# A change to a kernel

A Trainium2 kernel in Tile. Each change is traced through the code before it is run; then its result is given, and at the end why.

## The inputs

From the reference program:

~~~python
D_MODEL = 1024
BATCH = 1
SEQ = 256
DEPTH = 2
EPS = 1e-6
HEAD_DIM = 64
ATTN_Q_HEADS = 8
ATTN_KV_HEADS = 2
ATTN_GROUP = ATTN_Q_HEADS // ATTN_KV_HEADS
ATTN_WIDTH = ATTN_Q_HEADS * HEAD_DIM
KV_WIDTH = ATTN_KV_HEADS * HEAD_DIM
WINDOW = 128
ATTN_BLOCK = WINDOW
ROPE_THETA = 10000.0
SSM_HEADS = 8
SSM_HEAD_DIM = 64
SSM_WIDTH = SSM_HEADS * SSM_HEAD_DIM
SSM_GROUPS = 2
SSM_HEADS_PER_GROUP = SSM_HEADS // SSM_GROUPS
SSM_STATE = 128
CONV_WIDTH = 4
CONV_CH = SSM_WIDTH + 2 * SSM_GROUPS * SSM_STATE
CHUNK = 128
MIX_WIDTH = ATTN_WIDTH + SSM_WIDTH
IN_WIDTH = ATTN_WIDTH + 2 * KV_WIDTH + SSM_WIDTH + CONV_CH + SSM_HEADS
IN_SPLITS = [ATTN_WIDTH,
             ATTN_WIDTH + KV_WIDTH,
             ATTN_WIDTH + 2 * KV_WIDTH,
             ATTN_WIDTH + 2 * KV_WIDTH + SSM_WIDTH,
             ATTN_WIDTH + 2 * KV_WIDTH + SSM_WIDTH + CONV_CH]
FFN_DIM = 2816
N_EXPERTS = 8
TOP_K = 2
EXPERT_DIM = 3584
MOE_BLOCK = 256
N_DENSE = (DEPTH + 1) // 2
~~~

The reference program's inputs, by name, type and shape:

~~~text
x: float32 [1, 256, 1024]
c: float32 [1, 1024]
positions: int32 [1, 256]
ada_w: float32 [2, 1024, 6144]
ada_b: float32 [2, 6144]
norm_mix_g: float32 [2, 1024]
norm_ffn_g: float32 [2, 1024]
w_in: float32 [2, 1024, 2312]
w_out: float32 [2, 1024, 1024]
attn_sinks: float32 [2, 8]
conv_w: float32 [2, 4, 1024]
conv_b: float32 [2, 1024]
dt_bias: float32 [2, 8]
a_log: float32 [2, 8]
d_skip: float32 [2, 8]
ssm_norm_g: float32 [2, 512]
ffn_w_gate: float32 [1, 1024, 2816]
ffn_w_up: float32 [1, 1024, 2816]
ffn_w_down: float32 [1, 2816, 1024]
router_w: float32 [1, 1024, 8]
moe_w_gate: float32 [1, 8, 1024, 3584]
moe_w_up: float32 [1, 8, 1024, 3584]
moe_w_down: float32 [1, 8, 3584, 1024]
final_norm_g: float32 [1024]
~~~

## The kernel

This version passes the check below. Parts that the changes do not touch are left out, as marked.

~~~python
import numpy as np
from contextlib import ExitStack
import concourse.bass as bass
import concourse.tile as tile
from concourse import mybir
F32 = mybir.dt.float32
F32R = mybir.dt.float32r
I32 = mybir.dt.int32
U32 = mybir.dt.uint32
AF = mybir.ActivationFunctionType
OP = mybir.AluOpType
AX = mybir.AxisListType
P = 128
D = 1024
KT = D // P
T = 256
# ... lines 17 to 19 left out
FFN = 2816
# ... lines 21 to 29 left out
def two_pi_parts():
    left = 2.0 * np.pi
    parts = []
    for bits in (9, 11, 11):
# ... lines 34 to 36 left out
        parts.append(float(v))
        left -= v
    parts.append(float(np.float32(left)))
# ... lines 40 to 47 left out
    def hi(self, k, a=0, b=None):
# ... lines 49 to 51 left out
class Stream:
# ... lines 53 to 57 left out
        self.tiles = {}
# ... lines 59 to 70 left out
            t = self.raw_pool.tile([P, RAW], F32, name="raw")
# ... lines 72 to 76 left out
                self.nc.sync.dma_start(dst, src)
            self.tiles[self.loaded] = t
            self.loaded += 1
    def _split(self):
        if self.split_unit is None:
            j = self.split_to
            while j < len(self.units) and self.units[j]["kind"] != "w":
                j += 1
            if j >= self.loaded:
                return False
            self.split_unit, self.split_half = j, 0
            self.parts[j] = []
        nc, j = self.nc, self.split_unit
        u, t = self.units[j], self.tiles[j]
        h = u["n"] // 2
        a = h * self.split_half
        hi = self.split_pool.tile([P, RAW // 2], F32R, name="hi")
        lo = self.split_pool.tile([P, RAW // 2], F32R, name="lo")
        nc.scalar.activation(hi[:, :h], t[:, a:a + h], AF.Copy)
        nc.vector.tensor_tensor(lo[:, :h], t[:, a:a + h], hi[:, :h].bitcast(F32), op=OP.subtract)
        self.parts[j].append((hi, lo))
        self.split_half += 1
        self.split_count += 1
        if self.split_half == 2:
            self.split_unit, self.split_to = None, j + 1
            self.release(j)
        return True
    def prime(self, n=LOOK):
        while self.split_count < self.used_count + n and self._split():
            pass
    def take_cols(self, tag):
        parts = self.take(tag, 2).parts
        return [[[parts[n][i][:, k * 512:(k + 1) * 512] for i in range(2)] for k in range(2)] for n in range(2)]
    def take(self, tag, nk):
        j = self.next
        u = self.units[j]
        assert u["kind"] == "w" and u["tag"] == tag, (u["tag"], tag)
        self.next += 1
        while j not in self.parts or len(self.parts[j]) < 2:
            assert self._split()
        return Weight(self.parts.pop(j), nk, u["n"] // nk)
    def used(self):
        self.used_count += 1
        self.prime()
    def take_raw(self, tag):
        j = self.next
        u = self.units[j]
        assert u["kind"] == "raw" and u["tag"] == tag, (u["tag"], tag)
        self.next += 1
        return j, self.tiles[j]
    def release(self, j):
        self.done[j] = True
        self.pump()
def trunk(ctx, tc, x, c, positions, ada_w, ada_b, norm_mix_g, norm_ffn_g, w_in, w_out, attn_sinks,
          conv_w, conv_b, dt_bias, a_log, d_skip, ssm_norm_g, ffn_w_gate, ffn_w_up, ffn_w_down,
          router_w, moe_w_gate, moe_w_up, moe_w_down, final_norm_g, inv_freq, out, dbg=None):
    nc = tc.nc
    V, A, G, PE = nc.vector, nc.scalar, nc.gpsimd, nc.tensor
    const = ctx.enter_context(tc.tile_pool(name="const", bufs=1))
    raw_pool = ctx.enter_context(tc.tile_pool(name="raws", bufs=RAW_BUFS))
    split_pool = ctx.enter_context(tc.tile_pool(name="splits", bufs=SPLIT_BUFS))
    act = ctx.enter_context(tc.tile_pool(name="act", bufs=1))
    psum = ctx.enter_context(tc.tile_pool(name="psum", bufs=1, space=bass.MemoryType.PSUM))
    def ps(tag):
        return psum.tile([P, 512], F32, name="ps_" + tag, tag=tag, bufs={"w": 3, "m": 3, "d": 1, "a": 1}[tag])
    def bcast_rows(src, n, off=0):
        return bass.AP(tensor=src.tensor, offset=src.offset + off, ap=[[0, P], [1, n]])
    units = []
    def add_w(tag, loads, n):
        units.append(dict(kind="w", tag=tag, loads=loads, n=n))
    def add_cols(tag, w2d, c0, width):
        for kh in range(2):
            src = w2d[kh * 512:(kh + 1) * 512, c0:c0 + width].rearrange("(k p) f -> p k f", p=P)
            add_w(tag, [(0, 4 * width, src)], 4 * width)
    def add_rows(tag, w2d, r0, nrow):
        src = w2d[r0:r0 + nrow * P, :].rearrange("(k p) f -> p k f", p=P)
        add_w(tag, [(0, nrow * D, src)], nrow * D)
# ... lines 154 to 160 stand in the diff
            if width == 256:
                src = w_in[l, :, c0:c0 + width].rearrange("(k p) f -> p k f", p=P)
                out_.append(lambda s=src, t=tag: add_w((t, l), [(0, 8 * 256, s)], 8 * 256))
            else:
                for kh in range(2):
                    src = w_in[l, kh * 512:(kh + 1) * 512, c0:c0 + width].rearrange("(k p) f -> p k f", p=P)
                    out_.append(lambda s=src, t=tag, w=width: add_w((t, l), [(0, 4 * w, s)], 4 * w))
        return out_
    FCH = [(i * 512, min(512, FFN - i * 512)) for i in range((FFN + 511) // 512)]
    def ffn_units():
        out_ = []
        for ci, (c0, w) in enumerate(FCH):
            for half in range(0, w, 256):
                for wt, tag in ((ffn_w_gate[0], "g"), (ffn_w_up[0], "u")):
                    src = wt[:, c0 + half:c0 + half + 256].rearrange("(k p) f -> p k f", p=P)
                    out_.append(lambda s=src, t=tag: add_w((t, "ffn"), [(0, 2048, s)], 2048))
                src = ffn_w_down[0, c0 + half:c0 + half + 256, :].rearrange("(k p) f -> p k f", p=P)
                out_.append(lambda s=src: add_w(("d", "ffn"), [(0, 2048, s)], 2048))
        return out_
# ... lines 180 to 186 stand in the diff
    for k in range(KT):
        add_ada(0, 0, k)
    for f in win_units(0):
        f()
    for k in range(KT):
        add_ada(0, 1, k)
    for k2 in range(4):
        add_ada_half(0, 0, k2)
    wo_units(0)
    for k2 in range(4):
        add_ada_half(0, 1, k2)
    n_ffn = 3 * FFN // 256
    n_late = 3 * KT
    ada_at = [(i + 1) * n_late // n_ffn - i * n_late // n_ffn for i in range(n_ffn)]
    n = 0
    for i, f in enumerate(ffn_units()):
        f()
        for _ in range(ada_at[i]):
            add_ada(1, n // KT, n % KT)
            n += 1
    for f in win_units(1):
        f()
    wo_units(1)
    def add_down(e, ch):
        for hf in range(2):
            r0 = ch * 512 + hf * 256
            if (e, ch, hf) == (NE - 1, 6, 1):
                src = moe_w_down[0, e, r0:r0 + 256, :].rearrange("(k p) f -> p k f", p=P)
                add_w(("d", e), [(n * D, (n + 1) * D, src[:, :, n * 512:(n + 1) * 512]) for n in range(2)], 2048)
            else:
                add_rows(("d", e), moe_w_down[0, e], r0, 2)
    pend_d = None
    for e in range(NE):
        for ch in range(7):
            for wt, tag in ((moe_w_gate, "g"), (moe_w_up, "u")):
                add_cols((tag, e), wt[0, e], ch * 512, 512)
            if pend_d is not None:
                add_down(*pend_d)
            pend_d = (e, ch)
    add_down(*pend_d)
    S = Stream(nc, raw_pool, split_pool, units)
    xtok = act.tile([P, 2, D], F32, name="xtok", tag="A8")
    for b in range(2):
        nc.sync.dma_start(xtok[:, b, :], x[0, b * P:(b + 1) * P, :])
    rows1 = act.tile([P, P], F32, name="rows1", tag="sq", bufs=3)
    rows2 = act.tile([P, P], F32, name="rows2", tag="sq", bufs=3)
    o = 0
    col = {}
    for nm, t, n in (("nmg", norm_mix_g, 16), ("nfg", norm_ffn_g, 16), ("ng", ssm_norm_g, 8),
                     ("cb", conv_b, 16), ("cw", conv_w, 64), ("fg", final_norm_g, 8)):
        src = bass.AP(tensor=t.tensor, offset=t.offset, ap=[[P, n], [1, P]])
        nc.scalar.dma_start(rows1[o:o + n, :], src)
        col[nm] = o
        o += n
    nc.scalar.dma_start(rows2[0:8, :], bass.AP(tensor=c.tensor, offset=c.offset, ap=[[P, 8], [1, P]]))
    nc.scalar.dma_start(rows2[8:104, :], bass.AP(tensor=ada_b.tensor, offset=ada_b.offset, ap=[[P, 96], [1, P]]))
    S.pump()
    small = const.tile([P, 4, DEPTH * 8], F32)
    for i, t in enumerate((attn_sinks, dt_bias, a_log, d_skip)):
        nc.scalar.dma_start(small[:, i, :], bcast_rows(t, DEPTH * 8))
    sink_bc, dtb_bc, alog_bc, dsk_bc = (small[:, i, :] for i in range(4))
    pos_i = const.tile([P, 2], I32)
    nc.scalar.dma_start(pos_i, bass.AP(tensor=positions.tensor, offset=positions.offset, ap=[[1, P], [P, 2]]))
    ifr = const.tile([P, 32], F32)
    nc.scalar.dma_start(ifr, bcast_rows(inv_freq, 32))
    rw = const.tile([P, KT, NE], F32)
    nc.scalar.dma_start(rw, router_w[0].rearrange("(k p) e -> p k e", p=P))
    jp = const.tile([P, P], F32)
    G.iota(jp, pattern=[[1, P]], base=0, channel_multiplier=-1, allow_small_or_imprecise_dtypes=True)
    iota_t = const.tile([P, T], F32)
    G.iota(iota_t, pattern=[[1, T]], base=0, channel_multiplier=0, allow_small_or_imprecise_dtypes=True)
    ident = const.tile([P, P], F32)
    V.tensor_scalar(ident, jp, 0.0, None, op0=OP.is_equal)
    tri = const.tile([P, P], F32)
    V.tensor_scalar(tri, jp, 0.0, None, op0=OP.is_ge)
    before = const.tile([P, P], F32)
    V.tensor_scalar(before, jp, 0.0, None, op0=OP.is_gt)
# ... lines 264 to 287 left out
    V.tensor_scalar(half, half, 0.5, None, op0=OP.mult)
# ... lines 289 to 295 left out
    cth = act.tile([P, KT], F32, name="cth", tag="amp", bufs=2)
    A.activation(cth, ct, AF.Tanh)
    V.scalar_tensor_tensor(ct, cth, 1.0, ct, op0=OP.add, op1=OP.mult)
# ... lines 299 to 345 left out
    def ada_late(l, g, k):
        j, t = S.take_raw(("ada", l, g, k))
        if k == 0:
            ada_acc[g] = act.tile([P, 2048], F32, name="adacc", tag=("A8", "B8", "xbc")[g])
# ... lines 350 to 358 left out
    def ada_out(l, g, p):
        r = act.tile([P, 512], F32, name="adar", tag="adar")
        A.activation(r, p, AF.Copy)
# ... lines 362 to 367 left out
    def ada_half(l, part, k2):
# ... lines 369 to 379 left out
        if k2 == 3:
            r = act.tile([P, 512], F32, name="adar", tag="adar")
            A.activation(r, p, AF.Copy)
# ... lines 383 to 409 left out
    class Norm:
        def __init__(self):
            self.p = None
        def add(self, k):
            if self.p is None:
                self.p = ps("m")
            sq = act.tile([P, T], F32, name="sq", tag="sq", bufs=3)
            A.activation(sq, xT[:, k, :], AF.Square)
            i = k % 4
            PE.matmul(self.p[32 * i:32 * i + 32, 0:T], ones[:, 0:32], sq, start=(k < 4), stop=(k >= 4))
        def rstd(self):
            part = act.tile([P, T], F32, name="npart", tag="kT")
            A.activation(part, self.p[:, 0:T], AF.Copy)
# ... lines 423 to 432 left out
    def make_amp(l, which):
        amp = act.tile([P, KT], F32, name="amp", tag="amp", bufs=2)
# ... lines 435 to 437 left out
    def modulate(norm, l, which, amp):
        r = norm.rstd_bc()
        hi = act.tile([P, KT, T], F32R, name="act_hi", tag="act_hi")
        lo = act.tile([P, KT, T], F32R, name="act_lo", tag="act_lo")
        sh = mod(l, 3 * which)
        for k in range(KT):
            t = act.tile([P, T], F32, name="nt", tag="sq", bufs=3)
            V.scalar_tensor_tensor(t, xT[:, k, :], amp[:, k:k + 1], r, op0=OP.mult, op1=OP.mult)
            A.activation(hi[:, k, :], t, AF.Identity, bias=sh[:, k:k + 1])
            V.scalar_tensor_tensor(lo[:, k, :], t, sh[:, k:k + 1], hi[:, k, :].bitcast(F32), op0=OP.add, op1=OP.subtract)
        return hi, lo
    def mm3(o_, s_hi, s_lo, m_hi, m_lo, start, stop):
        PE.matmul(o_, s_hi, m_hi, start=start, stop=False, skip_group_check=True)
        PE.matmul(o_, s_hi, m_lo, start=False, stop=False, skip_group_check=True)
        PE.matmul(o_, s_lo, m_hi, start=False, stop=stop, skip_group_check=True)
    chains = []
    def spawn(gen):
        chains.append([gen, 0])
    def tick(n=1):
        for _ in range(n):
            for ch in list(chains):
                if ch[1] > 0:
                    ch[1] -= 1
                    continue
                try:
                    w_ = next(ch[0])
                    ch[1] = (w_ or 1) - 1
                except StopIteration:
                    chains.remove(ch)
    def drain():
        while chains:
            tick()
    def feat_tile(l, h, tag, width, extra):
        hi, lo = h
        b0, b1 = ps("w"), ps("w")
        bx = ps("m") if extra else None
        for kh in range(2):
            w = S.take((tag, l), 4)
            for hf in range(2):
                if extra:
                    for k in (2 * hf, 2 * hf + 1):
                        kk_ = kh * 4 + k
                        mm3(bx[0:8, 0:T], w.hi(k, 512, 520), w.lo(k, 512, 520), hi[:, kk_, :], lo[:, kk_, :],
                            kk_ == 0, kk_ == KT - 1)
                for i in range(4):
                    b = (b0, b1)[i // 2][:, (i % 2) * T:(i % 2 + 1) * T]
                    for k in (2 * hf, 2 * hf + 1):
                        kk_ = kh * 4 + k
                        mm3(b, w.hi(k, i * P, (i + 1) * P), w.lo(k, i * P, (i + 1) * P), hi[:, kk_, :], lo[:, kk_, :],
                            kk_ == 0 and i % 2 == 0, kk_ == KT - 1)
                    if i == 1:
                        tick()
                S.used()
                tick()
        return b0, b1, bx
    def tok_tile(l, h, tag, width):
        hi, lo = h
        bs = [ps("w"), ps("w")]
        nk = 2048 // width
        for kh in range(KT // nk):
            w = S.take((tag, l), nk)
            for hf in range(2):
                for b in range(2):
                    for k in range(hf * nk // 2, (hf + 1) * nk // 2):
                        kk_ = kh * nk + k
                        mm3(bs[b][:, 0:width], hi[:, kk_, b * P:(b + 1) * P], lo[:, kk_, b * P:(b + 1) * P],
                            w.hi(k), w.lo(k), kk_ == 0, kk_ == KT - 1)
                    if b == 0:
                        tick()
                S.used()
                tick()
        return bs
    def hv(t):
        return t.rearrange("p (h d) -> p h d", h=8)
    def per_head(t):
        return t[:, :, None].to_broadcast([P, 8, 64])
    def mixer(l, h):
        xbc = act.tile([P, 8, T], F32, name="xbc", tag="xbc")
        zy = act.tile([P, 2, 2, 512], F32, name="zy", tag="B8")
# ... lines 517 to 526 stand in the diff
        acs = act.tile([P, 16], F32, name="acs", tag="acs")
        nacs = act.tile([P, 16], F32, name="nacs", tag="nacs")
        eac = act.tile([P, 16], F32, name="eac", tag="eac")
        dtr = act.tile([8, T], F32, name="dtr", tag="kT")
        late = {}
        cbm = act.tile([P, 4, P], F32, name="cbm", tag="cbm")
        btok = act.tile([P, 2, P], F32, name="btok", tag="btok")
        gs = act.tile([P, 2, 2], F32, name="gs", tag="gs")
        hp = act.tile([P, 512], F32, name="hp", tag="hp")
        dt = dv[:, 5, :]
        def rope(src, nh, b, dst):
            n = nh * 64
            m1 = act.tile([P, 512], F32, name="rm1", tag="rm", bufs=2)
            m2 = act.tile([P, 512], F32, name="rm2", tag="rm", bufs=2)
            sv = src.rearrange("p (h d) -> p h d", d=64)
            m1v = m1[:, 0:n].rearrange("p (h d) -> p h d", d=64)
            m2v = m2[:, 0:n].rearrange("p (h d) -> p h d", d=64)
            V.tensor_tensor(m1v, sv, cs2[:, 0, b, :][:, None, :].to_broadcast([P, nh, 64]), op=OP.mult)
            for a_, b_ in ((0, 32), (32, 0)):
                sn = cs2[:, 1, b, a_:a_ + 32][:, None, :].to_broadcast([P, nh, 32])
                V.tensor_tensor(m2v[:, :, a_:a_ + 32], sv[:, :, b_:b_ + 32], sn, op=OP.mult)
            if nh == 8:
                dv_, a_, b_ = (t.rearrange(f, g=2, d=64) for t, f in ((dst, "p (i g d) -> p g i d"),
                                                                     (m1[:, 0:n], "p (g i d) -> p g i d"),
                                                                     (m2[:, 0:n], "p (g i d) -> p g i d")))
                V.tensor_tensor(dv_, a_, b_, op=OP.add)
            else:
                V.tensor_tensor(dst, m1[:, 0:n], m2[:, 0:n], op=OP.add)
        units_a = ((1, 0, 0), (1, 0, 1), (0, 0, 0), (1, 1, 0), (1, 1, 1), (0, 1, 0))
        def k_chain(bs):
            for b in range(2):
                rope(bs[b][:, 0:P], 2, b, kr[:, b, :])
                A.activation(vtok[:, b, :], bs[b][:, P:2 * P], AF.Copy)
            yield 1
            p = ps("m")
            for b in range(2):
                PE.transpose(p[:, b * P:(b + 1) * P], kr[:, b, :], ident)
            yield 1
            late["kT"] = act.tile([P, T], F32, name="kT", tag="kT")
            A.activation(late["kT"], p[:, 0:T], AF.Copy)
            ready.add("k")
        def attn_unit(n, g, hf):
            kT = late["kT"]
            nk = T if n else P
            nh = 2 if n else 4
            sm = act.tile([P, 512], F32, name="sm", tag="sm", bufs=4)
            smv = sm.rearrange("p (a b) -> p a b", a=nh)
            bk = ps("m")
            bkv = bk.rearrange("p (a b) -> p a b", a=nh)
            PE.matmul(bk, identb, (amask2 if n else amask4).rearrange("p a b -> p (a b)"), start=True, stop=False,
                      skip_group_check=True)
            for j in range(nh):
                i = hf * 2 + j if n else j
                PE.matmul(bkv[:, j, :], qT[g * 64:(g + 1) * 64, i, n * P:(n + 1) * P], kT[g * 64:(g + 1) * 64, 0:nk],
                          start=False, stop=True, skip_group_check=True)
            yield 1
            st = act.tile([P, 4, 4], F32, name="st", tag="st", bufs=3)
            mx, es, rs, rd = (st[:, i_, 0:nh] for i_ in range(4))
            h0 = l * 8 + g * 4 + (hf * 2 if n else 0)
            skv = sink_bc[:, h0:h0 + nh]
            V.tensor_reduce(mx, bkv, axis=AX.X, op=OP.max)
            V.scalar_tensor_tensor(mx, mx, 0.125, skv, op0=OP.mult, op1=OP.max)
            V.tensor_tensor(es, skv, mx, op=OP.subtract)
            V.tensor_scalar(mx, mx, -1.0, None, op0=OP.mult)
            yield 1
            A.activation(es, es, AF.Exp)
            for j in range(nh):
                A.activation(smv[:, j, :], bkv[:, j, :], AF.Exp, bias=mx[:, j:j + 1], scale=0.125, accum_out=rs[:, j:j + 1])
            yield 1
            V.tensor_tensor(rs, rs, es, op=OP.add)
# ... lines 597 to 603 stand in the diff
                for j in range(nh):
                    o_ = (kb * nh + j) * P
                    PE.transpose(p_[:, o_:o_ + P], smv[:, j, kb * P:(kb + 1) * P], ident)
            yield 1
            pt = act.tile([P, nb, nh, P], F32, name="pt", tag="pt", bufs=2)
            A.activation(pt.rearrange("p a b t -> p (a b t)"), p_, AF.Copy)
            yield 1
            av = ps("m")
            for j in range(nh):
                o_ = av[64 * (j % 2):64 * (j % 2) + 64, (j // 2) * P:(j // 2 + 1) * P]
# ... lines 614 to 621 stand in the diff
            qrs = {}
            for b in (1, 0):
# ... lines 624 to 630 stand in the diff
                    PE.transpose(p[:, i * P:(i + 1) * P], qrs[b][:, i * P:(i + 1) * P], ident)
# ... lines 632 to 648 stand in the diff
                src = (b0, b1)[i // 2][:, (i % 2) * T:(i % 2 + 1) * T]
                ci = base + i
                cw = [vt[:, col["cw"] + (l * 4 + j) * 8 + ci:][:, 0:1] for j in range(4)]
                cb = vt[:, col["cb"] + l * 8 + ci:][:, 0:1]
                acc = xbc[:, ci, :]
                A.activation(acc, src, AF.Identity, scale=cw[3], bias=cb)
                for s_ in (1, 2, 3):
                    V.scalar_tensor_tensor(acc[:, s_:], src[:, :T - s_], cw[3 - s_], acc[:, s_:], op0=OP.mult, op1=OP.add)
                yield 1
            for i in range(base, base + 4, 2):
                th = act.tile([P, 512], F32, name="th", tag="rm", bufs=2)
                xv = xbc[:, i:i + 2, :].rearrange("p i t -> p (i t)")
                A.activation(th, xv, AF.Tanh)
                V.scalar_tensor_tensor(xv, th, 1.0, xv, op0=OP.add, op1=OP.mult)
        mts = {}
        mixed = []
        ready = set()
        def wait_for(*keys):
            while not all(k in ready for k in keys):
                yield 1
        def bc_chain(b0, b1, bx):
            v_, e_, u_, s_, q_, _ = (dv[:, i, :] for i in range(6))
            A.activation(dtr, bx[0:8, 0:T], AF.Copy)
            yield 1
            dt_ps = ps("m")
            for b in range(2):
                PE.transpose(dt_ps[:, b * 8:(b + 1) * 8], dtr[:, b * P:(b + 1) * P], ident[0:8, 0:8])
            yield 1
            V.tensor_tensor(v_.rearrange("p (b h) -> p b h", b=2), dt_ps[:, 0:16].rearrange("p (b h) -> p b h", b=2),
                            dtb_bc[:, hcols][:, None, :].to_broadcast([P, 2, 8]), op=OP.add)
            V.scalar_tensor_tensor(u_, v_, -1.0, v_, op0=OP.mult, op1=OP.min)
            A.activation(e_, u_, AF.Exp)
            yield from conv(b0, b1, 4)
            V.tensor_scalar(u_, e_, 2.0, None, op0=OP.add)
            V.reciprocal(u_, u_)
            V.tensor_tensor(s_, e_, u_, op=OP.mult)
            V.tensor_tensor(u_, s_, s_, op=OP.mult)
            V.tensor_scalar(q_, u_, 1.0 / 17, None, op0=OP.mult)
            yield 1
            for dd in (15, 13, 11, 9):
                V.scalar_tensor_tensor(q_, q_, 1.0 / dd, u_, op0=OP.add, op1=OP.mult)
            yield 1
            for dd in (7, 5, 3):
                V.scalar_tensor_tensor(q_, q_, 1.0 / dd, u_, op0=OP.add, op1=OP.mult)
            V.scalar_tensor_tensor(q_, q_, 1.0, s_, op0=OP.add, op1=OP.mult)
            V.tensor_scalar(v_, v_, 0.0, None, op0=OP.max)
            V.scalar_tensor_tensor(dt, q_, 2.0, v_, op0=OP.mult, op1=OP.add)
            V.tensor_tensor(dta.rearrange("p (b h) -> p b h", b=2), dt.rearrange("p (b h) -> p b h", b=2),
                            aneg[:, hcols][:, None, :].to_broadcast([P, 2, 8]), op=OP.mult)
            ready.add("dt")
            yield 1
            cb_ps = ps("m")
            for ch in range(2):
                for g in range(2):
                    i = ch * 2 + g
                    PE.matmul(cb_ps[:, i * P:(i + 1) * P], xbc[:, 4 + g, ch * P:(ch + 1) * P],
                              xbc[:, 6 + g, ch * P:(ch + 1) * P], start=True, stop=True)
            yield 1
            A.activation(cbm.rearrange("p i t -> p (i t)"), cb_ps, AF.Copy)
            ac_ps = ps("m")
            PE.matmul(ac_ps[:, 0:16], tri, dta, start=True, stop=True)
            yield 1
            V.tensor_copy(acs, ac_ps[:, 0:16])
            V.tensor_scalar(nacs, ac_ps[:, 0:16], -1.0, None, op0=OP.mult)
            bt_ps = ps("m")
            for g in range(2):
                PE.transpose(bt_ps[:, g * P:(g + 1) * P], xbc[:, 4 + g, 0:P], ident)
            yield 1
            A.activation(btok.rearrange("p g n -> p (g n)"), bt_ps[:, 0:2 * P], AF.Copy)
            A.activation(eac[:, 8:16], acs[:, 8:16], AF.Exp)
            yield 1
# ... lines 720 to 726 stand in the diff
            for h4 in range(4):
                hh = ch * 8 + g * 4 + h4
                PE.matmul(bc[:, h4 * P:(h4 + 1) * P], dta[:, hh:hh + 1].to_broadcast([P, P]), tri, start=False, stop=True,
                          skip_group_check=True)
            yield 1
            mt = act.tile([P, 4, P], F32, name="mt", tag="mt" if ch == 0 else "sm", bufs=2 if ch == 0 else 4)
            mts[ch, g] = mt
            for h4 in range(4):
                hh = ch * 8 + g * 4 + h4
                A.activation(mt[:, h4, :], bc[:, h4 * P:(h4 + 1) * P], AF.Exp, bias=nacs[:, hh:hh + 1])
            if ch == 0:
                ec = eac[:, g * 4:g * 4 + 4]
                V.tensor_tensor(ec, bc.rearrange("p (h t) -> p h t", h=4)[:, :, P - 1], acs[:, g * 4:g * 4 + 4], op=OP.subtract)
                A.activation(ec, ec, AF.Exp)
            yield 1
            G.tensor_tensor(mt, mt, cbm[:, ch * 2 + g, :][:, None, :].to_broadcast([P, 4, P]), op=OP.mult)
            ready.add(("decay", ch, g))
        def x_chain(b0, b1):
            yield from conv(b0, b1, 0)
            yield 1
            yield from wait_for("dt")
            xdd = act.tile([P, 512], F32, name="xdd", tag="xdd")
            for b in range(2):
                p = ps("m")
                for i in range(4):
                    PE.transpose(p[:, i * P:(i + 1) * P], xbc[:, i, b * P:(b + 1) * P], ident)
                yield 1
                V.tensor_tensor(hv(xd[:, b, :]), hv(p), per_head(dt[:, b * 8:(b + 1) * 8]), op=OP.mult)
                V.tensor_tensor(hv(xs[:, b, :]), hv(p), per_head(dsk_bc[:, hcols]), op=OP.mult)
# ... lines 756 to 762 stand in the diff
            for g in range(2):
                PE.matmul(st_ps[:, g * 256:(g + 1) * 256], btok[:, g, :], xdd[:, g * 256:(g + 1) * 256], start=True, stop=True)
            yield 1
            A.activation(hp, st_ps, AF.Copy)
            for ch in range(2):
                y = yv[:, ch, :]
                yield from wait_for(("decay", ch, 0), ("decay", ch, 1))
                yd = ps("m")
                for hh in range(8):
                    PE.matmul(yd[:, hh * 64:(hh + 1) * 64], mts[ch, hh // 4][:, hh % 4, :], xd[:, ch, hh * 64:(hh + 1) * 64],
                              start=True, stop=True)
                if ch == 1:
                    yoff = ps("m")
                    for g in range(2):
                        PE.matmul(yoff[:, g * 256:(g + 1) * 256], xbc[:, 6 + g, P:T], hp[:, g * 256:(g + 1) * 256],
                                  start=True, stop=True)
                yield 1
                V.tensor_tensor(y, yd, xs[:, ch, :], op=OP.add)
                if ch == 1:
                    t_ = act.tile([P, 512], F32, name="yo", tag="rm", bufs=2)
                    V.tensor_tensor(hv(t_), hv(yoff), per_head(eac[:, 8:16]), op=OP.mult)
                    V.tensor_tensor(y, y, t_, op=OP.add)
            ready.add("y")
        def ssm_out(g):
            yield from wait_for("y", ("z", g))
            yg = yv[:, :, g * 256:(g + 1) * 256]
            V.tensor_tensor(yg, yg, zs[:, :, g * 256:(g + 1) * 256], op=OP.mult)
            yield 1
            for ch in range(2):
                j_ = act.tile([P, 256], F32, name="gj", tag="gj")
                A.activation(j_, yg[:, ch, :], AF.Square, accum_out=gs[:, g, ch:ch + 1])
            yield 1
            r = rsqrt(gs[:, g, :], 0.25 / 256, 2, "g")
            yield 1
            for ch in range(2):
                V.tensor_scalar(yg[:, ch, :], yg[:, ch, :], r[:, ch:ch + 1], None, op0=OP.mult)
            yield 1
            p_ = ps("m")
            for i in range(2):
                for ch in range(2):
                    o_ = i * T + ch * P
                    PE.transpose(p_[:, o_:o_ + P], yg[:, ch, i * P:(i + 1) * P], ident)
            yield from wait_for("win")
            yield 1
            mhi, mlo = mixed
            for i in range(2):
                m_ = 4 + g * 2 + i
                gcol = vt[:, col["ng"] + l * 4 + g * 2 + i:][:, 0:1]
                A.activation(mhi[:, m_, :], p_[:, i * T:(i + 1) * T], AF.Copy, scale=gcol)
                V.scalar_tensor_tensor(mlo[:, m_, :], p_[:, i * T:(i + 1) * T], gcol, mhi[:, m_, :].bitcast(F32),
# ... lines 813 to 822 stand in the diff
        for g in range(2):
            bz = tok_tile(l, h, f"z{g}", 256)
            for b in range(2):
                zv = zs[:, b, g * 256:(g + 1) * 256]
                A.activation(zv, bz[b][:, 0:256], AF.Tanh, scale=0.5)
                V.scalar_tensor_tensor(zv, zv, 1.0, bz[b][:, 0:256], op0=OP.add, op1=OP.mult)
            ready.add(("z", g))
        mhi = act.tile([P, KT, T], F32R, name="mx_hi", tag="act_hi")
        mlo = act.tile([P, KT, T], F32R, name="mx_lo", tag="act_lo")
        mixed.extend((mhi, mlo))
        ready.add("win")
        return mhi, mlo, ready
    def out_proj(l, m, norm, route=None):
        mhi, mlo, ready = m
        banks = [ps("w"), ps("w"), ps("w"), ps("d")]
        for n, kp in enumerate(WO_ORDER):
            while (("mix", kp) if kp < 2 else ("ssm", kp - 2)) not in ready:
                tick()
            w = S.take(("wo", l), 2)
            if n == 3 and route:
                route.prepare()
            for k in range(2):
                kk_ = 2 * kp + k
                last = n == 3 and k == 1
                for m_ in range(8):
                    b = banks[m_ // 2][:, (m_ % 2) * T:(m_ % 2 + 1) * T]
                    mm3(b, w.hi(k, m_ * P, (m_ + 1) * P), w.lo(k, m_ * P, (m_ + 1) * P), mhi[:, kk_, :], mlo[:, kk_, :],
                        n == 0 and k == 0 and m_ % 2 == 0, last)
                    if last:
                        V.scalar_tensor_tensor(xT[:, m_, :], b, mod(l, 2)[:, m_:m_ + 1], xT[:, m_, :], op0=OP.mult, op1=OP.add)
                        norm.add(m_)
                        if route:
                            route.add(m_)
                    if m_ == 3:
                        tick()
                S.used()
                tick()
        assert not chains
    def ffn(h, fill):
        hi, lo = h
        fill = list(fill)
        dn = [ps("w"), ps("w"), ps("w"), ps("d")]
        nh = FFN // 256
        count = [0]
        def filler():
            count[0] += 1
            for _ in range(ada_at[count[0] - 1]):
                fill.pop(0)()
        def proj(tag, i):
            b = ps("m")
            w = S.take((tag, "ffn"), 8)
            for hf in range(2):
                for m_ in range(2):
                    for k in range(4 * hf, 4 * hf + 4):
                        mm3(b[:, m_ * T:(m_ + 1) * T], w.hi(k, m_ * P, (m_ + 1) * P), w.lo(k, m_ * P, (m_ + 1) * P),
                            hi[:, k, :], lo[:, k, :], k == 0 and m_ == 0, k == KT - 1)
                S.used()
            filler()
            return b
        def down(i, hh, hl):
            w = S.take(("d", "ffn"), 2)
            for k in range(2):
                for m_ in range(8):
                    mm3(dn[m_ // 2][:, (m_ % 2) * T:(m_ % 2 + 1) * T], w.hi(k, m_ * P, (m_ + 1) * P),
                        w.lo(k, m_ * P, (m_ + 1) * P), hh[:, k, :], hl[:, k, :],
                        i == 0 and k == 0 and m_ % 2 == 0, i == nh - 1 and k == 1)
                S.used()
            filler()
        for i in range(nh):
            g = proj("g", i)
            u = proj("u", i)
            sg = act.tile([P, 512], F32, name="sg", tag="rm", bufs=2)
            A.activation(sg, g, AF.Silu)
            V.tensor_tensor(sg, sg, u, op=OP.mult)
            hh = act.tile([P, 2, T], F32R, name="hh", tag="mt", bufs=2)
            hl = act.tile([P, 2, T], F32R, name="hl", tag="pt", bufs=2)
            sgv = sg.rearrange("p (a b) -> p a b", a=2)
            A.activation(hh, sgv, AF.Copy)
            V.tensor_tensor(hl, sgv, hh.bitcast(F32), op=OP.subtract)
# ... lines 902 to 911 left out
    def overflow_expert(e, ecol, slot, gfull, htok_h, htok_l):
# ... lines 913 to 924 left out
        V.tensor_scalar(ecol, ecol, 1.0, None, op0=OP.add)
# ... lines 926 to 930 left out
        xg = act.tile([P, KT, P], F32, name="oxg", tag="xbc")
# ... lines 932 to 939 left out
        def load(w, r0, c0):
            t = act.tile([P, 512], F32, name="ow", tag="sm", bufs=4)
# ... lines 942 to 944 left out
        for ch in range(7):
            gu = []
            for w in (moe_w_gate, moe_w_up):
# ... lines 948 to 950 left out
                gu.append(b)
            sg = act.tile([P, 512], F32, name="osg", tag="mt", bufs=2)
# ... lines 953 to 957 left out
            ht = act.tile([P, 512], F32, name="oht_", tag="pt", bufs=2)
# ... lines 959 to 964 left out
        for n in range(2):
            ys.append(act.tile([P, 512], F32, name="oys", tag="qr", bufs=2))
            V.tensor_scalar(ys[n], y[n], info[:, 1:2], None, op0=OP.mult)
        oht = act.tile([P, T], F32, name="ooht", tag="kT")
# ... lines 969 to 974 left out
    class Route:
        def __init__(self, amp, norm):
            self.amp, self.norm = amp, norm
        def prepare(self):
            amp, sh = self.amp, mod(1, 3)
            xr = act.tile([P, 2, KT, P], F32, name="xr", tag="xbc")
# ... lines 981 to 992 left out
            for hf in range(2):
# ... lines 994 to 997 left out
                A.activation(self.shb[:, hf * 512:(hf + 1) * 512], p_, AF.Copy)
            self.lg = ps("a")
            self.xp = []
        def add(self, k):
            for b in range(2):
                PE.matmul(self.lg[:, b * NE:(b + 1) * NE], xT[:, k, b * P:(b + 1) * P], self.rwa[:, k, :],
                          start=(k == 0 and b == 0), stop=(k == KT - 1), skip_group_check=True)
            if k % 4 == 3:
                hf = k // 4
                for b in range(2):
                    p_ = ps("d" if hf and b else "w")
                    for j in range(4):
                        PE.matmul(p_[:, j * P:(j + 1) * P], xT[:, hf * 4 + j, b * P:(b + 1) * P], self.diag[:, hf * 4 + j, :],
                                  start=True, stop=True)
                    self.xp.append((hf, b, p_))
    def moe(route):
# ... lines 1014 to 1023 left out
        slot = act.tile([P, 2, NE], F32, name="slot", tag="slot")
# ... lines 1025 to 1041 left out
        for hf, b, p_ in route.xp:
            sl = slice(hf * 512, (hf + 1) * 512)
            t = act.tile([P, 512], F32, name="ht", tag="sm", bufs=4)
            V.scalar_tensor_tensor(t, p_, r[:, b:b + 1], route.shb[:, sl], op0=OP.mult, op1=OP.add)
            A.activation(htok_h[:, b, sl], t, AF.Copy)
            (G if (hf, b) != (0, 1) else V).tensor_tensor(htok_l[:, b, sl], t, htok_h[:, b, sl].bitcast(F32), op=OP.subtract)
        V.tensor_tensor(dd[:, 0, :], mx[:, :, 1], mx[:, :, 0], op=OP.subtract)
# ... lines 1049 to 1078 left out
        def gather_part(oh, k2):
            for src, dst in ((htok_h, xg[0]), (htok_l, xg[1])):
# ... lines 1081 to 1089 left out
                else:
                    A.activation(d_, p_, AF.Copy)
# ... lines 1092 to 1112 left out
        def transp(sg):
# ... lines 1114 to 1116 left out
            hh = act.tile([P, 4, P], F32R, name="hh", tag="mt", bufs=2)
            hl = act.tile([P, 4, P], F32R, name="hl", tag="pt", bufs=2)
            pv = p_.rearrange("p (j s) -> p j s", j=4)
            A.activation(hh, pv, AF.Copy)
            V.tensor_tensor(hl, pv, hh.bitcast(F32), op=OP.subtract)
# ... lines 1122 to 1137 left out
        def combine(e, y):
            gcol = inf[:, e, 1:2]
            yh, yl = [], []
            for n_ in range(2):
                yh.append(act.tile([P, 512], F32R, name="yh", tag="sm", bufs=4))
                yl.append(act.tile([P, 512], F32R, name="yl", tag="sm", bufs=4))
                A.activation(yh[n_], y[n_], AF.Copy, scale=gcol)
                V.scalar_tensor_tensor(yl[n_], y[n_], gcol, yh[n_].bitcast(F32), op0=OP.mult, op1=OP.subtract)
# ... lines 1146 to 1163 left out
        for e in range(NE):
# ... lines 1165 to 1167 left out
            for ch in range(7):
# ... lines 1169 to 1180 left out
                sg = act.tile([P, 512], F32, name="sg", tag="rm", bufs=2)
# ... lines 1182 to 1198 left out
    def prefinish(e, inf):
        rows = act.tile([P, 2, D], F32, name="rows", tag="xbc")
        gate, fgb = rows[:, 0], rows[:, 1]
        nc.scalar.dma_start(fgb, bcast_rows(final_norm_g, D))
        for hf in range(2):
# ... lines 1204 to 1207 left out
            A.activation(gate[:, hf * 512:(hf + 1) * 512], p_, AF.Copy)
# ... lines 1209 to 1211 left out
        V.tensor_scalar(oht, iota_t, idx, None, op0=OP.is_equal)
        banks = {}
        for hf, b in ((0, 0), (0, 1), (1, 0)):
# ... lines 1215 to 1221 left out
    def finish(e, y, fin, inf, last_down):
# ... lines 1223 to 1230 left out
        for hf in range(2):
            sl = slice(hf * 512, (hf + 1) * 512)
            t = act.tile([P, 512], F32, name="yt", tag="sm", bufs=4)
            yh = act.tile([P, 512], F32R, name="yh", tag="qr", bufs=2)
            yl = act.tile([P, 512], F32R, name="yl", tag="rm", bufs=2)
            V.scalar_tensor_tensor(t, y[hf], gcol, gate[:, sl], op0=OP.mult, op1=OP.mult)
            A.activation(yh, t, AF.Copy)
            V.tensor_tensor(yl, t, yh.bitcast(F32), op=OP.subtract)
# ... lines 1239 to 1247 left out
        for b in range(2):
            for hf in range(2):
                sl = slice(hf * 512, (hf + 1) * 512)
                if hf:
                    A.activation(ot[:, b, sl], ot[:, b, sl], AF.Copy, scale=r[:, b:b + 1])
# ... lines 1253 to 1293 left out
def kernel(**inputs):
    import concourse.bacc as bacc
    from concourse.bass_utils import run_bass_kernel_spmd
    nc = bacc.Bacc("TRN2", target_bir_lowering=False, num_devices=1)
    arrays, args = {}, []
    for name in _INS:
        a = np.ascontiguousarray(inputs[name])
        arrays["in_" + name] = a
        args.append(nc.dram_tensor("in_" + name, a.shape, mybir.dt.from_np(a.dtype), kind="ExternalInput").ap())
    f = inv_freq_table()
    arrays["in_inv_freq"] = f
    args.append(nc.dram_tensor("in_inv_freq", f.shape, mybir.dt.from_np(f.dtype), kind="ExternalInput").ap())
    args.append(nc.dram_tensor("out_0", (1, T, D), F32, kind="ExternalOutput").ap())
# ... lines 1307 to 1310 left out
~~~

## The check

Each version is built for the chip and then run in the instruction-level simulator with its race detector on. The run must end, and the outputs must be finite and agree with the reference within bounds. A version can fail by a data race, a semaphore race, a deadlock, NaN or inf, wrong values, a read of memory that it has not written, or a refusal by the build. The simulator fills memory that was never written with NaN and refuses most reads of bytes that still belong to an earlier tile. Tile gives a tile its slot at its first write; tiles of one tag take their slots in the order in which the code first writes them, while other ready work may be reordered; a deadlock over slots is found when the kernel is built. The race detector takes semaphore waits and drains, with what follows from them, as order. Queue order serves between TensorE's matmuls and transposes, except in the row-tile case below; on another engine it does not order a compute instruction's write after an earlier compute instruction's read, whatever the distance. It also counts as data races, when nothing orders them, two engines on one PSUM bank and 32-partition quadrant, reads included; two matmuls from different row tiles of one tiling mode into one bank and quadrant; and two Pool instructions in which different Q7 cores both read or both write the same 16 partitions, the cores being counted from each operand's start partition. A wait on an engine's compute instruction covers its earlier compute instructions. Most reads of SBUF or PSUM bytes last written under another tensor's name are refused, padding included.

## Change 1, to the kernel above

~~~diff
--- before.py
+++ after.py
@@ -154,7 +154,7 @@
     def add_ada(l, g, k):
         units.append(dict(kind="raw", tag=("ada", l, g, k), n=2048,
                           loads=[(0, 2048, ada_w[l, k * P:(k + 1) * P, g * 2048:(g + 1) * 2048])]))
-    WIN = [("bc", 1792, 520), ("x", 1280, 512), ("q", 0, 512), ("kv", 512, 256), ("z0", 768, 256), ("z1", 1024, 256)]
+    WIN = [("q", 0, 512), ("kv", 512, 256), ("bc", 1792, 520), ("x", 1280, 512), ("z0", 768, 256), ("z1", 1024, 256)]
     def win_units(l):
         out_ = []
         for tag, c0, width in WIN:
@@ -180,7 +180,7 @@
     def add_ada_half(l, part, k2):
         src = ada_w[l, k2 * 2 * P:(k2 + 1) * 2 * P, 4096 + part * D:4096 + (part + 1) * D].rearrange("(k p) f -> p k f", p=P)
         units.append(dict(kind="raw", tag=("adah", l, part, k2), n=2048, loads=[(0, 2048, src)]))
-    WO_ORDER = (2, 3, 0, 1)
+    WO_ORDER = (0, 1, 2, 3)
     def wo_units(l):
         for kp in WO_ORDER:
             add_rows(("wo", l), w_out[l], kp * 256, 2)
@@ -517,10 +517,10 @@
         zs, yv = zy[:, 0], zy[:, 1]
         xx = act.tile([P, 2, 2, 512], F32, name="xx", tag="A8")
         xs, xd = xx[:, 0], xx[:, 1]
-        mix = xs.rearrange("p b (a t) -> p (b a) t", t=T)
+        mix = []
         vtok = act.tile([P, 2, P], F32, name="vtok", tag="vtok")
         kr = act.tile([P, 2, P], F32, name="kr", tag="kr")
-        qT = xbc[:, 0:4, :]
+        qT = yv.rearrange("p b (a t) -> p (b a) t", t=T)
         hcols = slice(l * 8, (l + 1) * 8)
         dv = act.tile([P, 6, 16], F32, name="dv", tag="dv")
         dta = act.tile([P, 16], F32, name="dta", tag="dta")
@@ -597,7 +597,6 @@
             V.reciprocal(rd, rs)
             V.tensor_tensor(smv, smv, rd[:, :, None].to_broadcast([P, nh, nk]), op=OP.mult)
             yield 1
-            yield from wait_for("y")
             p_ = ps("m")
             nb = 2 if n else 1
             for kb in range(nb):
@@ -614,8 +613,8 @@
                 for kb in range(nb):
                     PE.matmul(o_, vtok[:, kb, g * 64:(g + 1) * 64], pt[:, kb, j, :], start=(kb == 0), stop=(kb == nb - 1))
             yield 1
-            m0 = g * 2 + (hf if n else 0)
-            A.activation(mix[:, m0:m0 + nh // 2, n * P:(n + 1) * P],
+            m0 = hf if n else 0
+            A.activation(mix[g][:, m0:m0 + nh // 2, n * P:(n + 1) * P],
                          av[:, 0:nh // 2 * P].rearrange("p (i t) -> p i t", t=P), AF.Copy)
             ready.add(("attn", n, g, hf))
         def q_chain(bsq):
@@ -624,7 +623,6 @@
                 qrs[b] = act.tile([P, 512], F32, name="qr", tag="qr", bufs=2)
                 rope(bsq[b], 8, b, qrs[b])
                 yield 1
-            yield from wait_for("xt")
             for b in (1, 0):
                 p = ps("m")
                 for i in range(4):
@@ -632,17 +630,17 @@
                 yield 1
                 A.activation(qT[:, :, b * P:(b + 1) * P], p.rearrange("p (i t) -> p i t", i=4), AF.Copy)
             yield from wait_for("k")
+            for g in range(2):
+                mix.append(act.tile([P, 2, T], F32, name="mix", tag="qr", bufs=2))
             for i, u in enumerate(units_a):
-                if i == 2:
-                    yield from wait_for("y")
                 spawn(attn_unit(*u))
                 yield 2
         def mix_chain(g):
             yield from wait_for("win", *(("attn",) + u for u in units_a if u[1] == g))
             mhi, mlo = mixed
             i = 2 * g
-            A.activation(mhi[:, i:i + 2, :], mix[:, i:i + 2, :], AF.Copy)
-            V.tensor_tensor(mlo[:, i:i + 2, :], mix[:, i:i + 2, :], mhi[:, i:i + 2, :].bitcast(F32), op=OP.subtract)
+            A.activation(mhi[:, i:i + 2, :], mix[g], AF.Copy)
+            V.tensor_tensor(mlo[:, i:i + 2, :], mix[g], mhi[:, i:i + 2, :].bitcast(F32), op=OP.subtract)
             ready.add(("mix", g))
         def conv(b0, b1, base):
             for i in range(4):
@@ -720,7 +718,7 @@
             for ch in range(2):
                 for g in range(2):
                     spawn(decay(ch, g))
-                    yield 3
+                    yield 1
         def decay(ch, g):
             bc = ps("m")
             PE.matmul(bc, identb, dmask4.rearrange("p a b -> p (a b)"), start=True, stop=False, skip_group_check=True)
@@ -756,7 +754,6 @@
                 if b == 0:
                     yield from wait_for(("decay", 0, 0), ("decay", 0, 1))
                     G.tensor_tensor(hv(xdd), hv(xd[:, 0, :]), per_head(eac[:, 0:8]), op=OP.mult)
-            ready.add("xt")
             yield from wait_for(("decay", 0, 0), ("decay", 0, 1))
             yield 1
             st_ps = ps("m")
@@ -813,10 +810,10 @@
                                        op0=OP.mult, op1=OP.subtract)
             ready.add(("ssm", g))
         S.prime()
+        spawn(q_chain(tok_tile(l, h, "q", 512)))
+        spawn(k_chain(tok_tile(l, h, "kv", 256)))
         spawn(bc_chain(*feat_tile(l, h, "bc", 520, True)))
         spawn(x_chain(*feat_tile(l, h, "x", 512, False)[:2]))
-        spawn(q_chain(tok_tile(l, h, "q", 512)))
-        spawn(k_chain(tok_tile(l, h, "kv", 256)))
         for g in range(2):
             spawn(ssm_out(g))
             spawn(mix_chain(g))
~~~

### Trace

**1. The diff, in order.**
- `WIN`: stream order becomes q, kv, bc, x, z0, z1.
- `WO_ORDER`: (0, 1, 2, 3), which sets both the unit order and the loop of `out_proj`.
- `mix`: from a view of `xs` (tag A8) to a list. `qT`: from `xbc[:, 0:4]` to a view of `yv` (half of `zy`, tag B8).
- `attn_unit`: the "y" wait before `p_` goes, and the output goes to `mix[g]`, with `m0` now 0 or `hf`.
- `q_chain`: the "xt" wait and the "y" wait at `i == 2` go. Two `mix` tiles are added in tag `qr` (bufs 2).
- `mix_chain` reads `mix[g]`.
- `bc_chain`: `yield 3` becomes `yield 1` between decays. `x_chain` no longer adds "xt".
- Spawn order becomes q, kv, bc, x. This moves every first write in tags m, w, kT, rm and sm relative to the others.

**2. Stream order.** Takes are now q, kv, bc, x, then z0, z1, and `WIN` lists the same. The assert in `take` holds. `wo_units` and `out_proj` share `WO_ORDER`, and the `n == 0` start and `n == 3` stop do not depend on `kp`. Route's `xr` (tag xbc) is written at `n == 3`, now after `("ssm", 1)`. That key needs "y", so every read of `xbc` is already emitted by then.

**3. Tick counts.** `tick()` runs each chain once; `yield 1` resumes on the next tick and `yield 2` skips one.
- The q `tok_tile` runs with no chains. `q_chain` is spawned after it.
- The kv `tok_tile` has width 256, so nk = 8, one kh, two hf and two ticks each: ticks 1 to 4.
- `feat_tile` for bc: 2 kh x 2 hf x 2 = 8 ticks, 5 to 12. `bc_chain` is spawned after tick 12.
- `feat_tile` for x: ticks 13 to 20, then `x_chain`.

`q_chain`: rope b=1 at 1, rope b=0 at 2, transposes at 3, copy and transposes at 4, last copy at 5, then it waits for "k".
`k_chain`: rope at 5, transposes at 6, and at 7 `late["kT"] = act.tile(..., tag="kT")` is written and "k" added. `q_chain` stands before it in the list, so it sees "k" at tick 8.
Units are spawned at ticks 8, 10, 12, 14, 16 and 18. `list(chains)` is a copy, so their first steps run at 9, 11, 13, 15, 17 and 19.

**4. Does `y` overwrite `qT` before the units read it?** Both now share `yv`. The last read of `qT` is in the first step of unit 5, at tick 19. `x_chain` does not exist before tick 20 ends, and its `V.tensor_tensor(y, yd, xs[:, ch, :], ...)` comes many steps later. Program order is therefore copy, reads, overwrite, on one tile that Tile tracks. `zs` is the other half. The suspicion closes.

**5. `mix` in tag `qr`.** `qrs[1]` and `qrs[0]` take the two slots, and their last readers are the transposes at ticks 3 and 4. `mix[0]` is first written at the end of unit (1,0,0) and `mix[1]` by a g = 1 unit, in allocation order. Every column gets written: n=1 with hf 0 and 1 fills columns 128 to 255 for i = 0 and 1, and n=0 fills columns 0 to 127 for both. A [P, 2, T] F32 tile is 2 KiB per partition, the same as `qr`. No fault here.

**6. PSUM tag w (3 banks).** First writes run q0, q1, kv0, kv1, b0, b1. kv1 needs one q bank, freed by rope at tick 1 before kv's b = 1 matmuls. b0 needs the other, freed at tick 2. b1 needs a kv bank, freed by `k_chain` at tick 5, which is after the i = 1 matmuls and before i = 2. No circle.

**7. Tag kT (one slot).** `act` has `bufs=1` and the tag has no override. Two mixer tiles use it: `dtr = act.tile([8, T], ..., tag="kT")` and `late["kT"]`. A slot goes to a tile at its first write, so the early `tile()` call for `dtr` counts for nothing. Before the change bc came first: `dtr` was written, transposed and done with, and `kT` followed. Now `kT` is first written at tick 7, and `A.activation(dtr, bx[0:8, 0:T], AF.Copy)` is the first step of `bc_chain`, at tick 13.

Who still reads `kT` after that? `PE.matmul(bkv[:, j, :], qT[...], kT[...])` in units 3, 4 and 5, at ticks 15, 17 and 19. The release of `kT` depends on all its accessors, so the `dtr` write must wait for matmuls that stand later in the code.

**8. Is that only a delay?** It would be one if the later `bk` matmuls could run ahead of `dtr`. Unit 3 writes its `bk = ps("m")` at tick 15. `bc_chain` at tick 14 has `dt_ps = ps("m")`, first written by `PE.transpose(dt_ps[...], dtr[...], ident[0:8, 0:8])`. Tiles of tag m are first written in code order, so unit 3's `bk` cannot be written before `dt_ps`. That gives:
- the `dt_ps` transpose waits for `dtr` (its input);
- `dtr` waits for the single kT slot, held by `kT`;
- the release of `kT` waits for the `bk` matmuls of units 3, 4 and 5;
- those `bk` tiles come after `dt_ps` in tag m.

The circle is closed. The first matmul of `bk` (`identb` with the mask) is the tile's first write and does not read `kT`, but it is still behind `dt_ps` in the tag.

**9. Can a free m bank break it?** The count of banks is not what blocks: the order of first writes in tag m does. In addition `bx`, which is in tag m, is held until `dtr` has read it, so only two banks remain. No removed wait could have let `dtr` in earlier. The circle appears already in layer 0 and rests on fixed Python tick counts.

**10. Remaining places.** `decay` with `yield 1` changes only spacing; `("decay", ch, g)` still guards the uses of `mts`. Removing "xt" leaves no waiter on it, since `q_chain` was the only printed one. `mix_chain` reads a F32 tile with ScalarE and VectorE, which is legal. The chains are all finished at `assert not chains`, since `n == 3` waits for `("ssm", 1)` and `n == 1` for `("mix", 1)`.

**11. Weighing.** Steps 2, 4, 5 and 6 close. Steps 7 and 8 find a wait circle through the single kT slot and the tag-m order, certain from the emission order. It is met while the build gives out slots, before any value is computed. The forecast is a deadlock found by the build.

Verdict before the run: it deadlocks (chance of passing: 5 in 100).

### Result

The version deadlocked.

~~~text
DeadlockException: Deadlock detected!
Tile dtr_369 (needed by I-769, InstActivation from kernel.py::669) is waiting for a slot of tag 'kT' of pool 'act' (bufs=1); all of that tag's slots are held by kT_622.
Tile hi_1541 (needed by I-1543, InstActivation from kernel.py::95) is waiting for a slot of tag 'hi' (without tag= or offset=, a tile's tag is its name) of pool 'splits' (bufs=5); all of that tag's slots are held by hi_1461, hi_1465, hi_1503, hi_1507, hi_1513.
Tile raw_1828 (needed by I-1829, InstDMACopy from kernel.py::77) is waiting for a slot of tag 'raw' (without tag= or offset=, a tile's tag is its name) of pool 'raws' (bufs=8); all of that tag's slots are held by raw_1332, raw_1351, raw_1469, raw_1511, raw_1545, raw_1603, raw_1816, raw_1822.
If the tiles on a line above must be live at the same time, raise bufs= for their tag or give some of them another tag.
  line 1304, in kernel: with tile.TileContext(nc) as tc, ExitStack() as ctx:
~~~

## Trying a fix

Steps 7 and 8 found this circle: dtr_369, needed by I-769, waits for the one kT slot held by kT_622. The hi_1541 and raw_1828 lines follow from the stalled work. The short-lived dtr needs a slot idle until `dt_ps`; tag gj has one of equal size.

~~~diff
--- before.py
+++ after.py
@@ -528,5 +528,5 @@
         nacs = act.tile([P, 16], F32, name="nacs", tag="nacs")
         eac = act.tile([P, 16], F32, name="eac", tag="eac")
-        dtr = act.tile([8, T], F32, name="dtr", tag="kT")
+        dtr = act.tile([8, T], F32, name="dtr", tag="gj")
         late = {}
         cbm = act.tile([P, 4, P], F32, name="cbm", tag="cbm")
~~~

`dtr` no longer waits for `kT`, so `dt_ps` can be written and the later `bk` tiles follow. The `gj` tiles come only after "y", long after `dtr` is read, and both shapes take 1 KiB per partition, so space does not grow. The risk is a second circle among the three m banks; counted by ticks, each full moment is relieved by independent reads. A hidden race remains possible, but less likely than a pass. Chance of passing: 85 in 100.

The patched version passed the check.

The run confirms that `dtr` held the kT slot's circle closed: with it in `gj` the build and the check pass, though the patched version was not run on a chip. The patch cures the fault for the check and keeps every part of the change. The forecast's "come only after "y"" holds within one layer; in layer 1 the `gj` tiles of layer 0 come before `dtr`, which takes the slot after them. Uses of `gj` in left-out lines were not seen.

## Why change 1 failed

The deciding rule is the check's: a slot is given at first write, and the tiles of one tag are first written in code order. Before the change the `bc` projection ran first, so `dtr` was written and read before `late["kT"]` was written, and one slot served both. The return leg through tag `m` does not stand in the message; it follows from that rule.

On a chip. The build stops while the instructions are being ordered, so no program exists and nothing reaches a chip.

The trace in hindsight. The forecast was right. Steps 7 and 8 decided it, and both hold against the code. The message confirms the waiter and the holder. The patched version keeps the same reordering and passes, which settles the doubts closed in steps 4, 5 and 6 on `qT`, `mix` and tag `w`, for the check only.

To carry over. When projections or chains are reordered, list the tiles that share a slot and check whether the earlier one's last reader still comes before the later one's first write. If it comes after, that is only a delay, unless that reader must itself wait for the later tile, for instance through data or through the order of first writes in another tag; then it is a deadlock. A tile allocated early holds nothing until it is written.
